# A change to a kernel

A Trainium2 kernel in Tile. Each change is traced through the code before it is run; then its result is given, and at the end why.

## The inputs

From the reference program:

~~~python
D_MODEL = 2048
BATCH = 1
SEQ = 512
DEPTH = 1
CHUNK = 64
N_META = 16
PAD_LEAD = CHUNK - N_META
EPS = 1e-6
SSD_HEADS = 32
SSD_HEAD_DIM = 64
D_SSD = SSD_HEADS * SSD_HEAD_DIM
SSD_GROUPS = 8
SSD_HEADS_PER_GROUP = SSD_HEADS // SSD_GROUPS
D_STATE = 128
CONV_WIDTH = 4
D_CONV = D_SSD + 2 * SSD_GROUPS * D_STATE
ATT_Q_HEADS = 16
ATT_KV_HEADS = 4
ATT_REP = ATT_Q_HEADS // ATT_KV_HEADS
ATT_HEAD_DIM = 64
D_ATT = ATT_Q_HEADS * ATT_HEAD_DIM
D_KV = ATT_KV_HEADS * ATT_HEAD_DIM
WINDOW = 128
WINDOW_CHUNKS = WINDOW // CHUNK
BAND = (WINDOW_CHUNKS + 1) * CHUNK
ROPE_THETA = 10000.0
D_MIX = D_SSD + D_ATT
D_IN_PROJ = D_SSD + D_CONV + SSD_HEADS + D_ATT + 2 * D_KV + D_ATT
kernel_name = "hymba_ssd_swa_sink_streaming_layer"
_drawn_inputs = setup_inputs
def setup_inputs(seed: int = 0) -> dict:
    key = jax.random.key(seed)
    ks = jax.random.split(key, 14)
    f32 = jnp.float32
    x = jax.random.normal(ks[0], (BATCH, SEQ, D_MODEL), f32)
    meta_tokens = jax.random.normal(ks[1], (N_META, D_MODEL), f32)
    norm_pre_w = 1.0 + 0.01 * jax.random.normal(ks[2], (DEPTH, D_MODEL), f32)
    w_in = jax.random.normal(ks[3], (DEPTH, D_MODEL, D_IN_PROJ), f32) * D_MODEL ** -0.5
    conv_w = jax.random.normal(ks[4], (DEPTH, CONV_WIDTH, D_CONV), f32) * CONV_WIDTH ** -0.5
    conv_b = 0.02 * jax.random.normal(ks[5], (DEPTH, D_CONV), f32)
    dt0 = jnp.exp(jax.random.uniform(ks[6], (DEPTH, SSD_HEADS), f32,
                                     minval=math.log(1e-3), maxval=math.log(1e-1)))
    dt_bias = dt0 + jnp.log(-jnp.expm1(-dt0))
    a_log = jnp.log(jax.random.uniform(ks[7], (DEPTH, SSD_HEADS), f32, minval=1.0, maxval=16.0))
    d_skip = 1.0 + 0.01 * jax.random.normal(ks[8], (DEPTH, SSD_HEADS), f32)
    ssd_norm_w = 1.0 + 0.01 * jax.random.normal(ks[9], (DEPTH, D_SSD), f32)
    attn_sinks = 0.5 * jax.random.normal(ks[10], (DEPTH, ATT_Q_HEADS), f32)
    w_out = jax.random.normal(ks[11], (DEPTH, D_MIX, D_MODEL), f32) * D_MIX ** -0.5
    norm_post_w = 1.0 + 0.01 * jax.random.normal(ks[12], (DEPTH, D_MODEL), f32)
    return {"x": x, "meta_tokens": meta_tokens, "norm_pre_w": norm_pre_w, "w_in": w_in,
            "conv_w": conv_w, "conv_b": conv_b, "dt_bias": dt_bias, "a_log": a_log,
            "d_skip": d_skip, "ssd_norm_w": ssd_norm_w, "attn_sinks": attn_sinks,
            "w_out": w_out, "norm_post_w": norm_post_w}
def setup_inputs(seed=0):
    import zlib
    import numpy as np
    out = dict(_drawn_inputs(seed))
    spreads = {}
    factors = {'norm_pre_w': 5.152,
     'd_skip': 64.0,
     'ssd_norm_w': 63.424,
     'attn_sinks': 8.0,
     'norm_post_w': 46.9,
     'conv_b': 8.0}
    for name, (base, spread) in spreads.items():
        noise = np.random.default_rng([zlib.crc32(name.encode()), seed]).standard_normal(out[name].shape)
        drawn = base * np.exp(spread * noise) if base else spread * noise
        out[name] = __import__('jax').numpy.asarray(drawn.astype(out[name].dtype))
    for name, factor in factors.items():
        out[name] = (out[name] * factor).astype(out[name].dtype)
    return out
~~~

## The kernel

This version passes the check below.

~~~python
from contextlib import ExitStack
import concourse.bass as bass
import concourse.tile as tile
from concourse import mybir
from concourse._compat import with_exitstack
F32 = mybir.dt.float32
F32R = mybir.dt.float32r
AF = mybir.ActivationFunctionType
ALU = mybir.AluOpType
AX = mybir.AxisListType
PSUM = bass.MemoryType.PSUM
DRAM = bass.MemoryType.DRAM
P = 128
D = 2048
NM = 16
S = 512
T = NM + S
NKT = D // P
NT = S // P
HB = NM + 256
NH = 32
EPS = 1e-6
N_TILES = 68
NKO = 24
NST = 2
C_ID, C_UC, C_MID, C_ONE, C_MSK, C_UM = 0, 128, 256, 384, 512, 640
C_COS, C_SIN = 656, 656 + T
C_TOT = 656 + 2 * T
P_CW, P_CB, P_NW, P_DS, P_SK, P_DTB, P_AL = 0, 128, 160, 176, 192, 200, 232
P_TOT = 264
@with_exitstack
def hybrid_layer(ctx, tc, x, meta, npre, w_in, w_dt, par, w_out, npost, cst, out):
    nc = tc.nc
    def sb(name, bufs=1, **kw):
        return tc.tile_pool(name=name, bufs=bufs, **kw)
    cpool = ctx.enter_context(sb("consts"))
    wpool = ctx.enter_context(sb("weights"))
    mapool = ctx.enter_context(sb("mix_att"))
    pj = ctx.enter_context(tc.tile_pool(name="pj", bufs=4, space=PSUM))
    wk = ctx.enter_context(tc.tile_pool(name="wk", bufs=4, space=PSUM))
    dpool = ctx.enter_context(tc.tile_pool(name="dram", bufs=1, space=DRAM))
    xpool = tc.alloc_tile_pool(name="xT", bufs=1)
    vpool = tc.alloc_tile_pool(name="conv", bufs=1)
    def bank(pool, name):
        return pool.tile([P, 512], F32, tag="b", name=name)
    kc = cpool.tile([P, C_COS], F32, name="kc")
    pr = cpool.tile([P, P_TOT], F32, name="pr")
    nc.scalar.dma_start(kc, cst[:, 0:C_COS])
    ident = kc[:, C_ID:C_ID + P]
    epsc = cpool.tile([P, 1], F32, name="epsc")
    nc.vector.memset(epsc, EPS)
    clock = [0.0]
    tasks = []
    def wake():
        while True:
            due = [t for t in tasks if t[0] <= clock[0]]
            if not due:
                return
            t = min(due, key=lambda v: v[0])
            tasks.remove(t)
            step(t[1])
    def step(gen):
        try:
            d = next(gen)
            tasks.append((clock[0] + d, gen))
        except StopIteration:
            pass
    def spawn(gen, delay=0.0):
        tasks.append((clock[0] + delay, gen))
    def tick(us):
        clock[0] += us
        wake()
    def pe(us):
        clock[0] += us
    NCI = 2 * N_TILES
    NCH = NCI + 4 * (NKO // 2)
    staged, ready = {}, {}
    nload, nsplit = [0], [0]
    def load(upto):
        while nload[0] < min(upto, NCH):
            n = nload[0]
            st = wpool.tile([P, 1024], F32, tag="st", bufs=NST, name=f"st{n}")
            if n < NCI:
                src = w_in[n // 2, :, 1024 * (n % 2):1024 * (n % 2 + 1)]
            else:
                src = w_out[(n - NCI) // (NKO // 2), (n - NCI) % (NKO // 2)]
            nc.sync.dma_start(st, src)
            staged[n] = st
            nload[0] += 1
    def split_w(upto):
        while nsplit[0] < min(upto, NCH):
            n = nsplit[0]
            st = staged.pop(n)
            hi = wpool.tile([P, 1024], F32R, tag="hi", bufs=3, name=f"hi{n}")
            lo = wpool.tile([P, 1024], F32R, tag="lo", bufs=3, name=f"lo{n}")
            nc.scalar.copy(hi, st)
            nc.vector.tensor_tensor(lo, st, hi.bitcast(F32), ALU.subtract)
            ready[n] = (hi, lo)
            nsplit[0] += 1
    def use(n):
        split_w(n + 3)
        load(n + 3 + NST)
        return ready.pop(n)
    xh = [None] * NKT
    xl = [None] * NKT
    for k in range(NKT):
        xh[k] = xpool.tile([P, T], F32R, name=f"xh{k}")
        xl[k] = xpool.tile([P, T], F32R, name=f"xl{k}")
    def k_step(pieces, wh, wl, k):
        for j, (wt, xt) in enumerate(((wh, xh), (wh, xl), (wl, xh))):
            for ps, a, b in pieces:
                nc.tensor.matmul(ps, wt, xt[k][:, a:b], start=(k == 0 and j == 0), stop=(k == NKT - 1 and j == 2))
    def banks(i, full):
        if full:
            return [(bank(pj, f"pa{i}")[:, 0:HB], 0, HB), (bank(pj, f"pb{i}")[:, 0:T - HB], HB, T)]
        return [(bank(pj, f"pa{i}"), NM, T)]
    wi = [0]
    def project(full, at=None):
        i = wi[0]
        wi[0] += 1
        pieces = banks(i, full)
        for h in range(2):
            hi, lo = use(2 * i + h)
            for kk in range(8):
                k_step(pieces, hi[:, kk * P:(kk + 1) * P], lo[:, kk * P:(kk + 1) * P], 8 * h + kk)
                if at is not None:
                    at(8 * h + kk)
                tick(0.675 if full else 0.648)
        return pieces
    dtT = cpool.tile([NH, T], F32, name="dtT")
    with sb("pro", side="right") as pp:
        nw = pp.tile([P, D], F32, name="nw")
        xts = {}
        for j in (1, 0, 2, 3, 4):
            r = P if j else NM
            xts[j] = pp.tile([P, D], F32, tag="x", bufs=5, name=f"x{j}")
            nc.sync.dma_start(xts[j][0:r], x[(j - 1) * P:j * P, :] if j else meta)
            if j == 0:
                nc.scalar.dma_start(nw, npre.partition_broadcast(P))
        wd = pp.tile([P, NKT * NH], F32, name="wd")
        nc.scalar.dma_start(wd, w_dt)
        nc.scalar.dma_start(pr, par)
        wdh = pp.tile([P, NKT, NH], F32R, name="wdh")
        wdl = pp.tile([P, NKT, NH], F32R, name="wdl")
        load(NST)
        def stats(j):
            r = P if j else NM
            xt = xts[j]
            junk = pp.tile([P, D], F32, tag="jk", bufs=1, name=f"jk{j}")
            ss = pp.tile([P, 2], F32, tag="ss", bufs=5, name=f"ss{j}")
            nc.scalar.activation(junk[0:r], xt[0:r], AF.Square, accum_out=ss[0:r, 0:1])
            nc.scalar.activation(ss[0:r, 1:2], ss[0:r, 0:1], AF.Sqrt, bias=epsc[0:r], scale=1.0 / D)
            nc.vector.reciprocal(ss[0:r, 1:2], ss[0:r, 1:2])
            nc.vector.scalar_tensor_tensor(xt[0:r], xt[0:r], ss[0:r, 1:2], nw[0:r], ALU.mult, ALU.mult)
        def turn(j):
            r = P if j else NM
            c0 = NM + (j - 1) * P if j else 0
            xt = xts[j]
            for q in range(4):
                tp = bank(wk, f"xt{j}_{q}")
                for kk in range(4):
                    k = 4 * q + kk
                    nc.tensor.transpose(tp[:, kk * P:kk * P + r], xt[0:r, k * P:(k + 1) * P], ident[0:r, 0:r])
                for kk in range(4):
                    k = 4 * q + kk
                    tv = tp[:, kk * P:kk * P + r]
                    nc.scalar.copy(xh[k][:, c0:c0 + r], tv)
                    nc.vector.tensor_tensor(xl[k][:, c0:c0 + r], tv, xh[k][:, c0:c0 + r].bitcast(F32), ALU.subtract)
        def dt_half(pd, half):
            a, b = ((0, HB), (HB, T))[half]
            for k in range(NKT):
                k_step([(pd, a, b)], wdh[:, k, :], wdl[:, k, :], k)
            nc.scalar.copy(dtT[:, a:b], pd)
        stats(1)
        stats(0)
        turn(1)
        stats(2)
        turn(0)
        turn(2)
        wdv = wd.rearrange("p (k c) -> p k c", c=NH)
        nc.scalar.copy(wdh, wdv)
        nc.vector.tensor_tensor(wdl, wdv, wdh.bitcast(F32), ALU.subtract)
        split_w(2)
        load(2 + NST)
        dt_half(bank(pj, "pdt0")[0:NH, 0:HB], 0)
        stats(3)
        pieces0 = banks(0, True)
        kt0 = [ready.pop(0), ready.pop(1)]
        for k in range(NKT):
            hi, lo = kt0[k // 8]
            kk = k % 8
            k_step(pieces0[0:1], hi[:, kk * P:(kk + 1) * P], lo[:, kk * P:(kk + 1) * P], k)
        turn(3)
        stats(4)
        turn(4)
        split_w(3)
        load(3 + NST)
        for k in range(NKT):
            hi, lo = kt0[k // 8]
            kk = k % 8
            k_step(pieces0[1:2], hi[:, kk * P:(kk + 1) * P], lo[:, kk * P:(kk + 1) * P], k)
        dt_half(bank(pj, "pdt1")[0:NH, 0:T - HB], 1)
        wi[0] = 1
    NJ = NT + 1
    W5 = NJ * NH
    dt = cpool.tile([P, NJ, NH], F32, name="dt")
    dtm = cpool.tile([NM, NH], F32, name="dtm")
    acs = cpool.tile([P, NT * NH], F32, name="acs")
    dte = cpool.tile([P, NT, NH], F32, name="dte")
    cdec = cpool.tile([P, NT * NH], F32, name="cdec")
    cw = cpool.tile([P, 32, 4], F32, name="cw")
    cb = cpool.tile([P, 32], F32, name="cb")
    hw = cpool.tile([P, 16], F32, name="hw")
    scr = dpool.tile([2, P, P], F32, name="scr")
    mix = [None] * NKO
    ap = tc.alloc_tile_pool(name="att", bufs=1, side="right", reuse_waits="tile")
    rt = ap.tile([P, 2 * T], F32, name="rt")
    nc.sync.dma_start(rt, cst[:, C_COS:C_TOT])
    cos, sin = rt[:, 0:T], rt[:, T:2 * T]
    def steps():
        sp = ap
        nc.vector.tensor_scalar(cw.rearrange("p a b -> p (a b)"), pr[:, P_CW:P_CW + P], 0.5, None, ALU.mult)
        nc.vector.tensor_scalar(cb, pr[:, P_CB:P_CB + 32], 0.5, None, ALU.mult)
        nc.vector.tensor_scalar(hw, pr[:, P_NW:P_NW + 16], 0.5, None, ALU.mult)
        tp = bank(wk, "dtp")
        for j in range(NT):
            nc.tensor.transpose(tp[:, j * NH:(j + 1) * NH], dtT[:, NM + j * P:NM + (j + 1) * P], ident[0:NH, 0:NH])
        nc.tensor.transpose(tp[0:NM, NT * NH:W5], dtT[:, 0:NM], ident[0:NH, 0:NH])
        pe(0.3)
        xr = sp.tile([P, NJ, NH], F32, name="xr")
        nc.vector.memset(xr, 0.0)
        bias = pr[:, P_DTB:P_DTB + NH]
        nc.vector.tensor_tensor(xr[:, 0:NT, :], tp[:, 0:NT * NH].rearrange("p (j h) -> p j h", h=NH),
                                bias.unsqueeze(1).to_broadcast([P, NT, NH]), ALU.add)
        nc.vector.tensor_tensor(xr[0:NM, NT, :], tp[0:NM, NT * NH:W5], bias[0:NM], ALU.add)
        u = sp.tile([P, NJ, NH], F32, name="u")
        w = sp.tile([P, NJ, NH], F32, name="w")
        lw = sp.tile([P, NJ, NH], F32, name="lw")
        ea = sp.tile([P, NH], F32, name="ea")
        nc.vector.scalar_tensor_tensor(u, xr, -1.0, xr, ALU.mult, ALU.min)
        nc.scalar.activation(u, u, AF.Exp)
        nc.scalar.activation(ea, pr[:, P_AL:P_AL + NH], AF.Exp)
        nc.vector.tensor_scalar(w, u, 1.0, None, ALU.add)
        nc.scalar.activation(lw, w, AF.Ln)
        nc.vector.scalar_tensor_tensor(u, w, -1.0, u, ALU.add, ALU.subtract)
        nc.vector.reciprocal(w, w)
        nc.vector.tensor_tensor(u, u, w, ALU.mult)
        nc.vector.tensor_tensor(lw, lw, u, ALU.subtract)
        nc.vector.scalar_tensor_tensor(dt, xr, 0.0, lw, ALU.max, ALU.add)
        da = sp.tile([P, NJ, NH], F32, name="da")
        nc.vector.scalar_tensor_tensor(da, dt, -1.0, ea.unsqueeze(1).to_broadcast([P, NJ, NH]), ALU.mult, ALU.mult)
        yield 14.0
        daf = da.rearrange("p j h -> p (j h)")
        cm = bank(wk, "cm")
        nc.tensor.matmul(cm[:, 0:P], kc[:, C_UC:C_UC + P], daf[:, 0:P], start=True, stop=True)
        nc.tensor.matmul(cm[:, P:2 * P], kc[:, C_MID:C_MID + P], daf[:, 0:P], start=True, stop=True)
        nc.tensor.matmul(cm[:, 2 * P:3 * P], kc[:, C_ONE:C_ONE + P], daf[:, 0:P], start=True, stop=True)
        nc.tensor.matmul(cm[0:NM, 3 * P:3 * P + NH], kc[0:NM, C_UM:C_UM + NM], daf[0:NM, P:W5], start=True, stop=True)
        pe(0.9)
        nc.vector.tensor_copy(acs, cm[:, 0:P])
        mid = sp.tile([P, P], F32, name="mid")
        nc.scalar.copy(mid, cm[:, P:2 * P])
        nc.scalar.activation(cdec, cm[:, 2 * P:3 * P], AF.Exp)
        en = sp.tile([P, P], F32, name="en")
        nc.vector.tensor_tensor(en, cm[:, 2 * P:3 * P], mid, ALU.subtract)
        nc.vector.tensor_tensor(en, en, acs, ALU.subtract)
        nc.scalar.activation(dte.rearrange("p j h -> p (j h)"), en, AF.Exp)
        nc.scalar.activation(dtm, cm[0:NM, 3 * P:3 * P + NH], AF.Exp)
        nc.vector.tensor_tensor(dtm, dtm, dt[0:NM, NT, :], ALU.mult)
        ec = sp.tile([P, P], F32, name="ec")
        nc.vector.tensor_tensor(ec, acs, mid, ALU.add)
        nc.scalar.activation(ec, ec, AF.Exp)
        yield 6.0
        tr = bank(wk, "tr")
        nc.tensor.transpose(tr[:, 0:P], acs, ident)
        nc.tensor.transpose(tr[:, P:2 * P], ec, ident)
        pe(0.25)
        rows = sp.tile([P, 2, P], F32, name="rows")
        nc.vector.tensor_copy(rows.rearrange("p a l -> p (a l)"), tr[:, 0:2 * P])
        yield 3.0
        nc.sync.dma_start(scr.rearrange("a r l -> r a l"), rows)
    kh = ap.tile([P, 4, T], F32R, name="kh")
    kl = ap.tile([P, 4, T], F32R, name="kl")
    vt = ap.tile([P, NT, 256], F32, name="vt")
    vm = ap.tile([NM, 256], F32, name="vm")
    pbuf = ap.tile([P, 8, 256], F32, name="pbuf")
    pbv = pbuf.rearrange("p (j c) k -> p j c k", c=2)
    nc.vector.memset(pbv[:, 0, 0, 80:144], 0.0)
    nc.vector.memset(pbv[:, 1:4, 0, 192:256], 0.0)
    nc.vector.memset(pbv[:, 1:4, 1, 0:64], 0.0)
    def rope(pieces, dst, name):
        base = pieces[0][1]
        for ps, a, b in pieces:
            n = b - a
            sw = ap.tile([P, 512], F32, tag="sw", bufs=1, name=f"sw{name}{a}")
            for r0, r1 in ((0, 32), (32, 0), (64, 96), (96, 64)):
                nc.scalar.copy(sw[r0:r0 + 32, 0:n], ps[r1:r1 + 32, :])
            d = dst[:, a - base:b - base]
            nc.vector.tensor_tensor(d, ps, cos[:, a:b], ALU.mult)
            nc.vector.tensor_tensor(sw[:, 0:n], sw[:, 0:n], sin[:, a:b], ALU.mult)
            nc.vector.tensor_tensor(d, d, sw[:, 0:n], ALU.add)
    def keys(t, pieces):
        kr = ap.tile([P, T], F32, tag="kr", bufs=1, name=f"kr{t}")
        rope(pieces, kr, f"k{t}")
        for hh in range(2):
            src = kr[64 * hh:64 * hh + 64, :]
            g = 2 * t + hh
            own = kh[64 * hh:64 * hh + 64, g, :]
            for half in (hh, 1 - hh):
                rows = slice(64 * half, 64 * half + 64)
                nc.scalar.activation(kh[rows, g, :], src, AF.Copy, scale=0.125)
            for half in range(2):
                rows = slice(64 * half, 64 * half + 64)
                nc.vector.scalar_tensor_tensor(kl[rows, g, :], src, 0.125, own.bitcast(F32),
                                               ALU.mult, ALU.subtract)
    def values(t, pieces):
        vv = ap.tile([P, T], F32, tag="kr", bufs=1, name=f"vv{t}")
        for ps, a, b in pieces:
            nc.scalar.copy(vv[:, a:b], ps)
        yield 2.5
        tp = bank(wk, f"vtp{t}")
        for j in range(NT):
            nc.tensor.transpose(tp[:, j * P:(j + 1) * P], vv[:, NM + j * P:NM + (j + 1) * P], ident)
        tq = bank(wk, f"vtq{t}")
        nc.tensor.transpose(tq[0:NM, 0:P], vv[:, 0:NM], ident)
        pe(0.5)
        nc.vector.tensor_copy(vt[:, :, t * P:(t + 1) * P], tp.rearrange("p (j c) -> p j c", c=P))
        nc.vector.tensor_copy(vm[:, t * P:(t + 1) * P], tq[0:NM, 0:P])
    keys(0, pieces0)
    spawn(steps(), 3.0)
    keys(1, project(True))
    spawn(values(0, project(True)))
    wake()
    spawn(values(1, project(True)))
    wake()
    gates = {}
    def attend(hp, pieces):
        kv = hp // 2
        qr = ap.tile([P, S], F32, tag="qr", bufs=1, name=f"qr{hp}")
        rope(pieces, qr, f"q{hp}")
        qs = ap.tile([P, 8, 2, 64], F32R, tag="qs", bufs=1, name=f"qs{hp}")
        for hh in range(2):
            own = slice(64 * hh, 64 * hh + 64)
            oth = slice(64 - 64 * hh, 128 - 64 * hh)
            qv = qr[own, :].rearrange("p (c t) -> p c t", t=64)
            nc.scalar.copy(qs[own, :, hh, :], qv)
            nc.vector.tensor_tensor(qs[oth, :, hh, :], qv, qs[own, :, hh, :].bitcast(F32), ALU.subtract)
        yield 8.0
        sink = pr[:, P_SK + hp:P_SK + hp + 1]
        mx = ap.tile([P, 8], F32, tag="mx", bufs=2, name=f"mx{hp}")
        ng = ap.tile([P, 8], F32, tag="ng", bufs=2, name=f"ng{hp}")
        sm = ap.tile([P, 8], F32, tag="sm", bufs=2, name=f"sm{hp}")
        es = ap.tile([P, 8], F32, tag="es", bufs=2, name=f"es{hp}")
        def span(i):
            if i < 2:
                return 0, (80, 144)[i], 0
            o = 64 * (i % 2)
            return o, o + 192, NM + (i // 2 - 1) * P + o
        for j in range(NT):
            sv = bank(wk, f"sc{hp}_{j}").rearrange("p (c k) -> p c k", c=2)
            for c in range(2):
                o0, o1, t0 = span(2 * j + c)
                lq = qs[:, 2 * j + c].rearrange("p h t -> p (h t)")
                nc.tensor.matmul(sv[:, c, o0:o1], lq, kh[:, kv, t0:t0 + o1 - o0], start=True, stop=False)
                nc.tensor.matmul(sv[:, c, o0:o1], lq, kl[:, kv, t0:t0 + o1 - o0], start=False, stop=True)
            pe(0.43)
            for i in (2 * j, 2 * j + 1):
                o0, o1, _ = span(i)
                nc.vector.tensor_reduce(mx[:, i:i + 1], sv[:, i % 2, o0:o1], AX.X, ALU.max)
            nc.vector.tensor_scalar(ng[:, 2 * j:2 * j + 2], mx[:, 2 * j:2 * j + 2], sink, -1.0, ALU.max, ALU.mult)
            for i in (2 * j, 2 * j + 1):
                o0, o1, _ = span(i)
                nc.scalar.activation(pbuf[:, i, o0:o1], sv[:, i % 2, o0:o1], AF.Exp, bias=ng[:, i:i + 1],
                                     accum_out=sm[:, i:i + 1])
        nc.scalar.activation(es, ng, AF.Exp, bias=sink)
        nc.vector.tensor_tensor(sm, sm, es, ALU.add)
        nc.vector.reciprocal(sm, sm)
        for i in range(8):
            o0, o1, _ = span(i)
            nc.vector.tensor_scalar(pbuf[:, i, o0:o1], pbuf[:, i, o0:o1], sm[:, i:i + 1], None, ALU.mult)
        yield 9.0
        pts = []
        tm = bank(wk, f"ptm{hp}")
        for sl in range(2):
            nc.tensor.transpose(tm[0:NM, sl * P:(sl + 1) * P], pbuf[:, sl, 0:16], ident)
        pm = ap.tile([NM, 2, 2, 64], F32, tag="pm", bufs=1, name=f"pm{hp}")
        nc.vector.tensor_copy(pm.rearrange("p a b c -> p (a b c)"), tm[0:NM, 0:2 * P])
        for kt in range(NT):
            nsl = 4 if kt < NT - 1 else 2
            tp = bank(wk, f"ptp{hp}_{kt}")
            for sl in range(nsl):
                i = 2 * kt + sl
                src = pbuf[:, i, 16:144] if i < 2 else (pbuf[:, i, 128:256] if sl < 2 else pbuf[:, i, 0:128])
                nc.tensor.transpose(tp[:, sl * P:(sl + 1) * P], src, ident)
            pe(0.11 * nsl)
            pt = ap.tile([P, 4, 2, 64], F32, tag="pt", bufs=4, name=f"pt{hp}_{kt}")
            nc.scalar.copy(pt.rearrange("p a b c -> p (a b c)")[:, 0:nsl * P], tp[:, 0:nsl * P])
            pts.append(pt)
            if kt % 2:
                yield 1.5
        yield 2.0
        av = bank(wk, f"av{hp}")
        for j in range(NT):
            terms = []
            for h in range(2):
                cs = slice(kv * 64, kv * 64 + 64)
                prev = (vm[:, cs], pm[:, :, h, :]) if j == 0 else (vt[:, j - 1, cs], pts[j - 1][:, 2:4, h, :])
                terms.append((prev, (vt[:, j, cs], pts[j][:, 0:2, h, :])))
            for s_ in range(2):
                for h in range(2):
                    lt, rh = terms[h][s_]
                    nc.tensor.matmul(av[h * 64:h * 64 + 64, j * P:(j + 1) * P], lt, rh,
                                     start=(s_ == 0), stop=(s_ == 1))
        pe(2.2)
        while hp not in gates:
            yield 1.0
        m = mapool.tile([P, S], F32, tag="m", bufs=8, name=f"ma{hp}")
        nc.vector.scalar_tensor_tensor(m, av, 0.5, gates[hp], ALU.mult, ALU.mult)
        mix[hp] = m
    for hp in range(8):
        spawn(attend(hp, project(False)))
        wake()
        gp = project(False)[0][0]
        gs = ap.tile([P, S], F32, tag="gs", bufs=2, name=f"gs{hp}")
        th = ap.tile([P, S], F32, tag="gt", bufs=1, name=f"gt{hp}")
        nc.scalar.activation(th, gp, AF.Tanh, scale=0.5)
        nc.vector.scalar_tensor_tensor(gs, th, 1.0, gp, ALU.add, ALU.mult)
        gates[hp] = gs
    ub = [vpool.tile([P, T + 3], F32, name=f"ub{i}") for i in range(2)]
    for t in ub:
        nc.vector.memset(t[:, 0:3], 0.0)
    nconv = [0]
    def conv(pieces, ct, tag, bufs):
        uu = ub[nconv[0] % 2]
        nconv[0] += 1
        for ps, a, b in pieces:
            nc.scalar.copy(uu[:, 3 + a:3 + b], ps)
        dst = vpool.tile([P, T], F32, tag=tag, bufs=bufs, name=f"cv{ct}")
        th = vpool.tile([P, T], F32, tag="th", bufs=1, name=f"ct{ct}")
        nc.vector.tensor_scalar(dst, uu[:, 3:3 + T], cw[:, ct, 3:4], cb[:, ct:ct + 1], ALU.mult, ALU.add)
        for tap in (2, 1, 0):
            nc.vector.scalar_tensor_tensor(dst, uu[:, tap:tap + T], cw[:, ct, tap:tap + 1], dst, ALU.mult, ALU.add)
        nc.scalar.activation(th, dst, AF.Tanh)
        nc.vector.scalar_tensor_tensor(dst, th, 1.0, dst, ALU.add, ALU.mult)
        return dst
    acsv = acs.rearrange("p (j h) -> p j h", h=NH)
    cdv = cdec.rearrange("p (j h) -> p j h", h=NH)
    scv = scr.rearrange("a (j h) l -> a h j l", h=NH)
    pools = {}
    def open_pools():
        ap.release()
        pools["y"] = tc.alloc_tile_pool(name="mix_y", bufs=1, side="right", reuse_waits="tile")
        pools["s"] = tc.alloc_tile_pool(name="ssd", bufs=1, side="right", reuse_waits="tile")
    grp = {}
    def cb_task(g, bT, cT):
        spool = pools["s"]
        cbp = bank(wk, f"cbp{g}")
        btp = bank(wk, f"btp{g}")
        bmp = bank(wk, f"bmp{g}")
        for j in range(NT):
            cs = slice(NM + j * P, NM + (j + 1) * P)
            nc.tensor.matmul(cbp[:, j * P:(j + 1) * P], bT[:, cs], cT[:, cs], start=True, stop=True)
        for j in range(NT):
            cs = slice(NM + j * P, NM + (j + 1) * P)
            nc.tensor.transpose(btp[:, j * P:(j + 1) * P], bT[:, cs], ident)
        nc.tensor.transpose(bmp[0:NM, 0:P], bT[:, 0:NM], ident)
        pe(1.4)
        cbm = spool.tile([P, NT, P], F32, tag="cbm", bufs=1, name=f"cbm{g}")
        nc.vector.tensor_tensor(cbm, cbp.rearrange("p (j l) -> p j l", l=P),
                                kc[:, C_MSK:C_MSK + P].unsqueeze(1).to_broadcast([P, NT, P]), ALU.mult)
        bt = spool.tile([P, NT, P], F32, tag="bt", bufs=1, name=f"bt{g}")
        nc.scalar.copy(bt.rearrange("p j n -> p (j n)"), btp)
        bm = spool.tile([NM, P], F32, tag="bm", bufs=1, name=f"bm{g}")
        nc.vector.tensor_copy(bm, bmp[0:NM, 0:P])
        grp[g] = (cbm, bt, bm)
        return
        yield
    rows_of, gate_of, unit = {}, {}, {}
    def row_task(u_):
        spool = pools["s"]
        h0 = 2 * u_
        ev = spool.tile([P, NT, P], F32, tag="ev", bufs=2, name=f"ev{u_}")
        rr = []
        for h in range(2):
            R = spool.tile([P, NT, P], F32, tag="R", bufs=3, name=f"R{u_}_{h}")
            nc.sync.dma_start(R, scv[0, h0 + h].partition_broadcast(P))
            nc.sync.dma_start(ev[64 * h:64 * h + 64], scv[1, h0 + h].partition_broadcast(64))
            rr.append(R)
        rows_of[u_] = (ev, rr)
        yield 5.0
        for h in range(2):
            R = rr[h]
            for j in range(NT):
                nc.vector.tensor_scalar(R[:, j, :], R[:, j, :], acsv[:, j, h0 + h:h0 + h + 1], 0.0,
                                        ALU.subtract, ALU.min)
            nc.scalar.activation(R, R, AF.Exp)
    def unit_task(u_, xs, cT):
        spool = pools["s"]
        g, ct = divmod(u_, 2)
        h0 = 2 * u_
        ev, mm = rows_of.pop(u_)
        cbm, bt, bm = grp[g]
        for h in range(2):
            nc.vector.tensor_tensor(mm[h], mm[h], cbm, ALU.mult)
        yield 5.0
        xp = bank(wk, f"xp{u_}")
        for j in range(NT):
            nc.tensor.transpose(xp[:, j * P:(j + 1) * P], xs[:, NM + j * P:NM + (j + 1) * P], ident)
        xm = bank(wk, f"xm{u_}")
        nc.tensor.transpose(xm[0:NM, 0:P], xs[:, 0:NM], ident)
        pe(0.55)
        xmd = spool.tile([NM, 2, 64], F32, tag="xmd", bufs=1, name=f"xmd{u_}")
        nc.vector.tensor_tensor(xmd, xm[0:NM, 0:P].rearrange("p (h c) -> p h c", c=64),
                                dtm[:, h0:h0 + 2].unsqueeze(2).to_broadcast([NM, 2, 64]), ALU.mult)
        xd = spool.tile([P, NT, 2, 64], F32, tag="xd", bufs=2, name=f"xd{u_}")
        nc.vector.tensor_tensor(xd, xp.rearrange("p (j h c) -> p j h c", h=2, c=64),
                                dt[:, 0:NT, h0:h0 + 2].unsqueeze(3).to_broadcast([P, NT, 2, 64]), ALU.mult)
        xe = spool.tile([P, NT - 1, 2, 64], F32, tag="xe", bufs=1, name=f"xe{u_}")
        nc.gpsimd.tensor_tensor(xe, xd[:, 0:NT - 1],
                                dte[:, 0:NT - 1, h0:h0 + 2].unsqueeze(3).to_broadcast([P, NT - 1, 2, 64]), ALU.mult)
        yield 3.0
        yd = bank(wk, f"yd{u_}")
        for j in range(NT):
            for h in range(2):
                nc.tensor.matmul(yd[64 * h:64 * h + 64, j * P:(j + 1) * P], xd[:, j, h, :], mm[h][:, j, :],
                                 start=True, stop=True)
        pe(1.1)
        yy = spool.tile([P, S], F32, tag="yy", bufs=2, name=f"yy{u_}")
        nc.vector.scalar_tensor_tensor(yy, xs[:, NM:T], pr[:, P_DS + u_:P_DS + u_ + 1], yd, ALU.mult, ALU.add)
        yield 1.5
        stp = bank(wk, f"stp{u_}")
        nc.tensor.matmul(stp[:, 0:P], bm, xmd.rearrange("p h c -> p (h c)"), start=True, stop=True)
        for j in range(NT - 1):
            nc.tensor.matmul(stp[:, (j + 1) * P:(j + 2) * P], bt[:, j, :],
                             xe[:, j].rearrange("p h c -> p (h c)"), start=True, stop=True)
        pe(0.9)
        st = spool.tile([P, NT, 2, 64], F32, tag="sta", bufs=1, name=f"sta{u_}")
        spv = stp.rearrange("p (j h c) -> p j h c", h=2, c=64)
        nc.vector.tensor_copy(st[:, 0], spv[:, 0])
        for j in range(NT - 1):
            for h in range(2):
                nc.vector.scalar_tensor_tensor(st[:, j + 1, h, :], st[:, j, h, :], cdv[:, j, h0 + h:h0 + h + 1],
                                               spv[:, j + 1, h, :], ALU.mult, ALU.add)
        yield 4.5
        yo = bank(wk, f"yo{u_}")
        for j in range(NT):
            nc.tensor.matmul(yo[:, j * P:(j + 1) * P], st[:, j].rearrange("p h c -> p (h c)"),
                             cT[:, NM + j * P:NM + (j + 1) * P], start=True, stop=True)
        pe(0.9)
        evf = ev.rearrange("p j l -> p (j l)")
        nc.vector.tensor_tensor(evf, yo, evf, ALU.mult)
        nc.vector.tensor_tensor(yy, yy, evf, ALU.add)
        while u_ not in gate_of:
            yield 0.7
        nc.vector.tensor_tensor(yy, yy, gate_of.pop(u_), ALU.mult)
        sq = spool.tile([P, S], F32, tag="sq", bufs=2, name=f"sq{u_}")
        nc.scalar.activation(sq, yy, AF.Square, scale=0.5)
        unit[u_] = (yy, sq)
        if ct == 0:
            return
        y0, sq0 = unit.pop(u_ - 1)
        nc.vector.tensor_tensor(sq0, sq0, sq, ALU.add)
        yield 3.0
        msp = bank(wk, f"ms{g}")
        nc.tensor.matmul(msp, kc[:, C_ONE:C_ONE + P], sq0, start=True, stop=True)
        pe(0.9)
        nc.scalar.activation(sq, msp, AF.Sqrt, bias=epsc, scale=1.0 / 256)
        nc.vector.reciprocal(sq, sq)
        for v, yt in ((u_ - 1, y0), (u_, yy)):
            m = pools["y"].tile([P, S], F32, tag="m", bufs=16, name=f"my{v}")
            nc.vector.scalar_tensor_tensor(m, yt, hw[:, v:v + 1], sq, ALU.mult, ALU.mult)
            mix[8 + v] = m
    def splitting(ks):
        for k in ks:
            mh[k] = o_pool(k).tile([P, S], F32R, name=f"mh{k}")
            ml[k] = o_pool(k).tile([P, S], F32R, name=f"ml{k}")
            nc.scalar.copy(mh[k], mix[k])
            nc.vector.tensor_tensor(ml[k], mix[k], mh[k].bitcast(F32), ALU.subtract)
    for g in range(8):
        cT = conv(project(True), 24 + g, "cT", 2)
        if g == 0:
            while any(True for _ in tasks):
                clock[0] = min(t[0] for t in tasks)
                wake()
            open_pools()
        bT = conv(project(True), 16 + g, "bT", 2)
        spawn(cb_task(g, bT, cT), 6.5)
        for ct in range(2):
            u_ = 2 * g + ct
            spawn(row_task(u_), 3.0)
            xs = conv(project(True), u_, "xs", 2)
            spawn(unit_task(u_, xs, cT), 0.0)
            wake()
            zp = project(False)[0][0]
            th = vpool.tile([P, T], F32, tag="th", bufs=1, name=f"zt{u_}")
            nc.scalar.activation(th[:, 0:S], zp, AF.Tanh, scale=0.5)
            zs = pools["s"].tile([P, S], F32, tag="zs", bufs=1, name=f"zs{u_}")
            nc.vector.scalar_tensor_tensor(zs, th[:, 0:S], 1.0, zp, ALU.add, ALU.mult)
            gate_of[u_] = zs
    assert wi[0] == N_TILES
    mh, ml = [None] * NKO, [None] * NKO
    vpool.release()
    xpool.release()
    o1 = ctx.enter_context(sb("o1", reuse_waits="tile"))
    o2 = []
    xr = [None] * NT
    def o_pool(k):
        if k < 16:
            return o1
        if not o2:
            assert not tasks
            pools["s"].release()
            o2.append(tc.alloc_tile_pool(name="o2", bufs=1, side="right", reuse_waits="tile"))
        return o2[0]
    npw = o1.tile([P, D], F32, name="npw") if False else None
    ot = {}
    splitting([0, 1])
    ssq = None
    for b in range(4):
        pool = wk if b % 2 else pj
        pss = [bank(pool, f"po{b}_{t}") for t in range(NT)]
        for c in range(NKO // 2):
            hi, lo = use(NCI + b * (NKO // 2) + c)
            if b == 0 and 2 * c + 3 < NKO:
                splitting([2 * c + 2, 2 * c + 3])
            if b == 0 and c == NKO // 2 - 1:
                npw = o1.tile([P, D], F32, name="npw")
                ssq = o1.tile([P, NT, 4], F32, name="ssq")
                nc.sync.dma_start(npw, npost.partition_broadcast(P))
            seq = [(kk, t) for kk in range(2) for t in range(NT)]
            if c == NKO // 2 - 1:
                seq = [(kk, t) for t in range(NT) for kk in range(2)]
            for kk, t in seq:
                k = 2 * c + kk
                cs = slice(t * P, (t + 1) * P)
                wh, wl = hi[:, kk * 512:(kk + 1) * 512], lo[:, kk * 512:(kk + 1) * 512]
                for i, (a, w_) in enumerate(((mh, wh), (mh, wl), (ml, wh))):
                    nc.tensor.matmul(pss[t], a[k][:, cs], w_, start=(k == 0 and i == 0), stop=(k == NKO - 1 and i == 2))
                tick(0.648)
        for t in range(NT):
            mp, nb = (mapool, 8) if b < 2 else (pools["y"], 16)
            o = mp.tile([P, S], F32, tag="m", bufs=nb, name=f"o{b}_{t}")
            jk = o1.tile([P, S], F32, tag="jk", bufs=1, name=f"ojk{b}_{t}")
            nc.scalar.activation(jk, pss[t], AF.Square, accum_out=ssq[:, t, b:b + 1])
            nc.vector.tensor_tensor(o, pss[t], npw[:, b * 512:(b + 1) * 512], ALU.mult)
            ot[b, t] = o
        if b == 2:
            for t in range(NT):
                if t < 1:
                    xr[t] = o1.tile([P, D], F32, name=f"xr{t}")
                    nc.sync.dma_start(xr[t], x[t * P:(t + 1) * P, :])
                    xr[t] = [xr[t][:, b2 * 512:(b2 + 1) * 512] for b2 in range(4)]
                elif t < 3:
                    xr[t] = []
                    for b2 in range(4):
                        xq = pools["y"].tile([P, S], F32, tag="m", bufs=16, name=f"xr{t}_{b2}")
                        nc.sync.dma_start(xq, x[t * P:(t + 1) * P, b2 * 512:(b2 + 1) * 512])
                        xr[t].append(xq)
    xr[3] = []
    for b2 in range(2):
        xq = wpool.tile([P, 1024], F32, tag="st", bufs=NST, name=f"xr3_{b2}")
        nc.sync.dma_start(xq, x[3 * P:, b2 * 1024:(b2 + 1) * 1024])
        xr[3] += [xq[:, 0:512], xq[:, 512:1024]]
    for t in range(NT):
        rs = o1.tile([P, 2], F32, tag="ors", bufs=4, name=f"ors{t}")
        nc.vector.tensor_reduce(rs[:, 0:1], ssq[:, t, :], AX.X, ALU.add)
        nc.scalar.activation(rs[:, 1:2], rs[:, 0:1], AF.Sqrt, bias=epsc, scale=1.0 / D)
        nc.vector.reciprocal(rs[:, 1:2], rs[:, 1:2])
        for b in range(4):
            nc.vector.scalar_tensor_tensor(ot[b, t], ot[b, t], rs[:, 1:2], xr[t][b], ALU.mult, ALU.add)
            nc.sync.dma_start(out[t * P:(t + 1) * P, b * 512:(b + 1) * 512], ot[b, t])
    o2[0].release()
    pools["y"].release()
def _constants():
    import numpy as np
    c = np.zeros((P, C_TOT), np.float32)
    i = np.arange(P)
    c[:, C_ID:C_ID + P] = np.eye(P)
    before = (i < 64).astype(np.float32)
    c[:, C_UC:C_UC + P] = (i[:, None] <= i[None, :]).astype(np.float32) - before[:, None]
    c[:, C_MID:C_MID + P] = before[:, None]
    c[:, C_ONE:C_ONE + P] = 1.0
    c[:, C_MSK:C_MSK + P] = i[:, None] <= i[None, :]
    c[:NM, C_UM:C_UM + NM] = i[:NM, None] > i[None, :NM]
    inv = (10000.0 ** (-np.arange(32, dtype=np.float64) / 32)).astype(np.float32)
    ang = (np.arange(T, dtype=np.float32)[None, :] * inv[:, None]).astype(np.float64)
    sgn = np.where((i // 32) % 2 == 0, -1.0, 1.0)
    c[:, C_COS:C_COS + T] = np.cos(ang)[i % 32]
    c[:, C_SIN:C_SIN + T] = np.sin(ang)[i % 32] * sgn[:, None]
    return c
def kernel(**inputs):
    import numpy as np
    import concourse.bacc as bacc
    from concourse.bass_utils import run_bass_kernel_spmd
    a = {k: np.asarray(v) for k, v in inputs.items()}
    w = a["w_in"][0]
    cols = [np.arange(7200 + 128 * t, 7328 + 128 * t) for t in range(4)]
    for hp in range(8):
        cols.append(np.arange(6176 + 128 * hp, 6304 + 128 * hp))
        cols.append(np.arange(7712 + 128 * hp, 7840 + 128 * hp))
    for g in range(8):
        cols.append(np.arange(2048 + 3072 + 128 * g, 2048 + 3072 + 128 * (g + 1)))
        cols.append(np.arange(2048 + 2048 + 128 * g, 2048 + 2048 + 128 * (g + 1)))
        for ct in range(2):
            u = 2 * g + ct
            cols.append(np.arange(2048 + 128 * u, 2048 + 128 * (u + 1)))
            cols.append(np.arange(128 * u, 128 * (u + 1)))
    wv = w.reshape(NKT, P, -1)
    w_in = np.stack([wv[:, :, c[0]:c[-1] + 1].transpose(1, 0, 2).reshape(P, NKT * P) for c in cols])
    w_dt = wv[:, :, 6144:6176].transpose(1, 0, 2).reshape(P, NKT * NH)
    order = list(range(16, 24)) + list(range(16))
    w_out = a["w_out"][0].reshape(NKO, P, 4, 512)[order].reshape(NKO // 2, 2, P, 4, 512)
    w_out = w_out.transpose(3, 0, 2, 1, 4).reshape(4, NKO // 2, P, 1024)
    par = np.concatenate([
        a["conv_w"][0].reshape(4, 32, P).transpose(2, 1, 0).reshape(P, P),
        a["conv_b"][0].reshape(32, P).T,
        a["ssd_norm_w"][0].reshape(16, P).T,
        np.repeat(a["d_skip"][0], 64).reshape(16, P).T,
        np.repeat(a["attn_sinks"][0], 64).reshape(8, P).T,
        np.broadcast_to(a["dt_bias"][0], (P, NH)),
        np.broadcast_to(a["a_log"][0], (P, NH)),
    ], axis=1)
    arrs = {"x": a["x"][0], "meta": a["meta_tokens"], "npre": a["norm_pre_w"][0], "w_in": w_in, "w_dt": w_dt,
            "par": par, "w_out": w_out, "npost": a["norm_post_w"][0], "cst": _constants()}
    nc = bacc.Bacc("TRN2", target_bir_lowering=False, num_devices=1)
    arrays, args = {}, []
    for name, v in arrs.items():
        v = np.ascontiguousarray(v)
        arrays[f"in_{name}"] = v
        args.append(nc.dram_tensor(f"in_{name}", v.shape, mybir.dt.from_np(v.dtype), kind="ExternalInput").ap())
    args.append(nc.dram_tensor("out_0", (S, D), F32, kind="ExternalOutput").ap())
    with tile.TileContext(nc) as tc:
        hybrid_layer(tc, *args)
    r = run_bass_kernel_spmd(nc, [arrays], core_ids=[0])
    return r.results[0]["out_0"].reshape(1, S, D)
~~~

## The check

Each version is built for the chip and then run in the instruction-level simulator with its race detector on. The run must end, and the outputs must be finite and agree with the reference within bounds. A version can fail by a data race, a semaphore race, a deadlock, NaN or inf, wrong values, a read of memory that it has not written, or a refusal by the build. The simulator fills memory that was never written with NaN and refuses most reads of bytes that still belong to an earlier tile. Tile gives a tile its slot at its first write; tiles of one tag take their slots in the order in which the code first writes them, while other ready work may be reordered; a deadlock over slots is found when the kernel is built. The race detector takes semaphore waits and drains, with what follows from them, as order. Queue order serves between TensorE's matmuls and transposes, except in the row-tile case below; on another engine it does not order a compute instruction's write after an earlier compute instruction's read, whatever the distance. It also counts as data races, when nothing orders them, two engines on one PSUM bank and 32-partition quadrant, reads included; two matmuls from different row tiles of one tiling mode into one bank and quadrant; and two Pool instructions in which different Q7 cores both read or both write the same 16 partitions, the cores being counted from each operand's start partition. A wait on an engine's compute instruction covers its earlier compute instructions. Most reads of SBUF or PSUM bytes last written under another tensor's name are refused, padding included.

## Change 1, to the kernel above

~~~diff
--- before.py
+++ after.py
@@ -43,10 +43,10 @@
     vpool = tc.alloc_tile_pool(name="conv", bufs=1)
     def bank(pool, name):
         return pool.tile([P, 512], F32, tag="b", name=name)
+    ident = cpool.tile([P, P], F32, name="ident")
+    nc.sync.dma_start(ident, cst[:, C_ID:C_ID + P])
     kc = cpool.tile([P, C_COS], F32, name="kc")
     pr = cpool.tile([P, P_TOT], F32, name="pr")
-    nc.scalar.dma_start(kc, cst[:, 0:C_COS])
-    ident = kc[:, C_ID:C_ID + P]
     epsc = cpool.tile([P, 1], F32, name="epsc")
     nc.vector.memset(epsc, EPS)
     clock = [0.0]
@@ -101,11 +101,12 @@
         split_w(n + 3)
         load(n + 3 + NST)
         return ready.pop(n)
-    xh = [None] * NKT
-    xl = [None] * NKT
-    for k in range(NKT):
-        xh[k] = xpool.tile([P, T], F32R, name=f"xh{k}")
-        xl[k] = xpool.tile([P, T], F32R, name=f"xl{k}")
+    xhg, xlg = [], []
+    for q in range(4):
+        xhg.append(xpool.tile([P, 4, T], F32R, name=f"xh{q}"))
+        xlg.append(xpool.tile([P, 4, T], F32R, name=f"xl{q}"))
+    xh = [xhg[k // 4][:, k % 4, :] for k in range(NKT)]
+    xl = [xlg[k // 4][:, k % 4, :] for k in range(NKT)]
     def k_step(pieces, wh, wl, k):
         for j, (wt, xt) in enumerate(((wh, xh), (wh, xl), (wl, xh))):
             for ps, a, b in pieces:
@@ -129,29 +130,36 @@
         return pieces
     dtT = cpool.tile([NH, T], F32, name="dtT")
     with sb("pro", side="right") as pp:
+        nwr = pp.tile([1, D], F32, name="nwr")
+        nc.scalar.dma_start(nwr, npre.unsqueeze(0))
+        one = pp.tile([1, P], F32, name="one")
+        nc.vector.memset(one, 1.0)
         nw = pp.tile([P, D], F32, name="nw")
+        wd = pp.tile([P, NKT * NH], F32, name="wd")
+        wdh = pp.tile([P, NKT, 2 * NH], F32R, name="wdh")
+        ss = [pp.tile([P, 2], F32, name=f"ss{j}") for j in range(NT + 1)]
+        nc.scalar.activation(ss[4][:, 0:1], epsc, AF.Sqrt)
         xts = {}
-        for j in (1, 0, 2, 3, 4):
+        for j in range(NT + 1):
             r = P if j else NM
-            xts[j] = pp.tile([P, D], F32, tag="x", bufs=5, name=f"x{j}")
+            xts[j] = pp.tile([P, D], F32, tag="x", bufs=4, name=f"x{j}")
+            if j == 4:
+                nc.sync.dma_start(pr, par)
+                nc.sync.dma_start(kc, cst[:, 0:C_COS])
             nc.sync.dma_start(xts[j][0:r], x[(j - 1) * P:j * P, :] if j else meta)
-            if j == 0:
-                nc.scalar.dma_start(nw, npre.partition_broadcast(P))
-        wd = pp.tile([P, NKT * NH], F32, name="wd")
-        nc.scalar.dma_start(wd, w_dt)
-        nc.scalar.dma_start(pr, par)
-        wdh = pp.tile([P, NKT, NH], F32R, name="wdh")
-        wdl = pp.tile([P, NKT, NH], F32R, name="wdl")
-        load(NST)
+            if j == 2:
+                nc.sync.dma_start(wd, w_dt)
+            if j == 3:
+                load(NST)
         def stats(j):
             r = P if j else NM
+            junk = pp.tile([P, D], F32, tag="jk", bufs=1, name=f"jk{j}")
+            nc.scalar.activation(junk[0:r], xts[j][0:r], AF.Square, accum_out=ss[j][0:r, 0:1])
+            nc.scalar.activation(ss[j][0:r, 1:2], ss[j][0:r, 0:1], AF.Sqrt, bias=epsc[0:r], scale=1.0 / D)
+            nc.vector.reciprocal(ss[j][0:r, 1:2], ss[j][0:r, 1:2])
+        def norm(j):
             xt = xts[j]
-            junk = pp.tile([P, D], F32, tag="jk", bufs=1, name=f"jk{j}")
-            ss = pp.tile([P, 2], F32, tag="ss", bufs=5, name=f"ss{j}")
-            nc.scalar.activation(junk[0:r], xt[0:r], AF.Square, accum_out=ss[0:r, 0:1])
-            nc.scalar.activation(ss[0:r, 1:2], ss[0:r, 0:1], AF.Sqrt, bias=epsc[0:r], scale=1.0 / D)
-            nc.vector.reciprocal(ss[0:r, 1:2], ss[0:r, 1:2])
-            nc.vector.scalar_tensor_tensor(xt[0:r], xt[0:r], ss[0:r, 1:2], nw[0:r], ALU.mult, ALU.mult)
+            nc.vector.scalar_tensor_tensor(xt, xt, ss[j][:, 1:2], nw, ALU.mult, ALU.mult)
         def turn(j):
             r = P if j else NM
             c0 = NM + (j - 1) * P if j else 0
@@ -161,45 +169,59 @@
                 for kk in range(4):
                     k = 4 * q + kk
                     nc.tensor.transpose(tp[:, kk * P:kk * P + r], xt[0:r, k * P:(k + 1) * P], ident[0:r, 0:r])
-                for kk in range(4):
-                    k = 4 * q + kk
-                    tv = tp[:, kk * P:kk * P + r]
-                    nc.scalar.copy(xh[k][:, c0:c0 + r], tv)
-                    nc.vector.tensor_tensor(xl[k][:, c0:c0 + r], tv, xh[k][:, c0:c0 + r].bitcast(F32), ALU.subtract)
-        def dt_half(pd, half):
+                tv = tp.rearrange("p (k t) -> p k t", t=P)[:, :, 0:r]
+                dh = xhg[q][:, :, c0:c0 + r]
+                nc.scalar.copy(dh, tv)
+                nc.vector.tensor_tensor(xlg[q][:, :, c0:c0 + r], tv, dh.bitcast(F32), ALU.subtract)
+        def dt_half(half):
             a, b = ((0, HB), (HB, T))[half]
+            pd = bank(pj, f"pdt{half}")[0:2 * NH, 0:b - a]
             for k in range(NKT):
-                k_step([(pd, a, b)], wdh[:, k, :], wdl[:, k, :], k)
-            nc.scalar.copy(dtT[:, a:b], pd)
-        stats(1)
-        stats(0)
+                nc.tensor.matmul(pd, wdh[:, k, :], xh[k][:, a:b], start=(k == 0), stop=False)
+                nc.tensor.matmul(pd[0:NH], wdh[:, k, 0:NH], xl[k][:, a:b], start=False, stop=(k == NKT - 1))
+            nc.scalar.copy(dtT[:, a:b], pd[NH:2 * NH])
+            nc.vector.tensor_tensor(dtT[:, a:b], dtT[:, a:b], pd[0:NH], ALU.add)
+        def k_half(half):
+            for k in range(NKT):
+                hi, lo = kt0[k // 8]
+                kk = k % 8
+                k_step(pieces0[half:half + 1], hi[:, kk * P:(kk + 1) * P], lo[:, kk * P:(kk + 1) * P], k)
+        for q in range(4):
+            bp = bank(pj, f"nwp{q}")
+            nc.tensor.matmul(bp, one, nwr[:, q * 512:(q + 1) * 512], start=True, stop=True)
+            nc.scalar.copy(nw[:, q * 512:(q + 1) * 512], bp)
+            if q == 0:
+                stats(0)
+            if q == 1:
+                stats(1)
+        x0 = xts[0][0:NM]
+        nc.gpsimd.tensor_scalar(x0, x0, ss[0][0:NM, 1:2], None, ALU.mult)
+        nc.gpsimd.tensor_tensor(x0, x0, nw[0:NM], ALU.mult)
+        norm(1)
+        stats(2)
+        norm(2)
         turn(1)
-        stats(2)
         turn(0)
+        stats(3)
         turn(2)
         wdv = wd.rearrange("p (k c) -> p k c", c=NH)
-        nc.scalar.copy(wdh, wdv)
-        nc.vector.tensor_tensor(wdl, wdv, wdh.bitcast(F32), ALU.subtract)
+        nc.scalar.copy(wdh[:, :, 0:NH], wdv)
+        nc.vector.tensor_tensor(wdh[:, :, NH:2 * NH], wdv, wdh[:, :, 0:NH].bitcast(F32), ALU.subtract)
+        norm(3)
         split_w(2)
         load(2 + NST)
-        dt_half(bank(pj, "pdt0")[0:NH, 0:HB], 0)
-        stats(3)
+        dt_half(0)
+        stats(4)
+        turn(3)
+        norm(4)
         pieces0 = banks(0, True)
         kt0 = [ready.pop(0), ready.pop(1)]
-        for k in range(NKT):
-            hi, lo = kt0[k // 8]
-            kk = k % 8
-            k_step(pieces0[0:1], hi[:, kk * P:(kk + 1) * P], lo[:, kk * P:(kk + 1) * P], k)
-        turn(3)
-        stats(4)
+        k_half(0)
         turn(4)
         split_w(3)
         load(3 + NST)
-        for k in range(NKT):
-            hi, lo = kt0[k // 8]
-            kk = k % 8
-            k_step(pieces0[1:2], hi[:, kk * P:(kk + 1) * P], lo[:, kk * P:(kk + 1) * P], k)
-        dt_half(bank(pj, "pdt1")[0:NH, 0:T - HB], 1)
+        k_half(1)
+        dt_half(1)
         wi[0] = 1
     NJ = NT + 1
     W5 = NJ * NH
@@ -217,8 +239,10 @@
     rt = ap.tile([P, 2 * T], F32, name="rt")
     nc.sync.dma_start(rt, cst[:, C_COS:C_TOT])
     cos, sin = rt[:, 0:T], rt[:, T:2 * T]
+    ones = cpool.tile([P, P], F32R, name="ones")
     def steps():
         sp = ap
+        nc.vector.tensor_copy(ones, kc[:, C_ONE:C_ONE + P])
         nc.vector.tensor_scalar(cw.rearrange("p a b -> p (a b)"), pr[:, P_CW:P_CW + P], 0.5, None, ALU.mult)
         nc.vector.tensor_scalar(cb, pr[:, P_CB:P_CB + 32], 0.5, None, ALU.mult)
         nc.vector.tensor_scalar(hw, pr[:, P_NW:P_NW + 16], 0.5, None, ALU.mult)
@@ -317,7 +341,7 @@
         vv = ap.tile([P, T], F32, tag="kr", bufs=1, name=f"vv{t}")
         for ps, a, b in pieces:
             nc.scalar.copy(vv[:, a:b], ps)
-        yield 2.5
+        yield 3.5
         tp = bank(wk, f"vtp{t}")
         for j in range(NT):
             nc.tensor.transpose(tp[:, j * P:(j + 1) * P], vv[:, NM + j * P:NM + (j + 1) * P], ident)
@@ -345,7 +369,7 @@
             qv = qr[own, :].rearrange("p (c t) -> p c t", t=64)
             nc.scalar.copy(qs[own, :, hh, :], qv)
             nc.vector.tensor_tensor(qs[oth, :, hh, :], qv, qs[own, :, hh, :].bitcast(F32), ALU.subtract)
-        yield 8.0
+        yield 9.0
         sink = pr[:, P_SK + hp:P_SK + hp + 1]
         mx = ap.tile([P, 8], F32, tag="mx", bufs=2, name=f"mx{hp}")
         ng = ap.tile([P, 8], F32, tag="ng", bufs=2, name=f"ng{hp}")
@@ -502,7 +526,7 @@
         cbm, bt, bm = grp[g]
         for h in range(2):
             nc.vector.tensor_tensor(mm[h], mm[h], cbm, ALU.mult)
-        yield 5.0
+        yield 6.5
         xp = bank(wk, f"xp{u_}")
         for j in range(NT):
             nc.tensor.transpose(xp[:, j * P:(j + 1) * P], xs[:, NM + j * P:NM + (j + 1) * P], ident)
@@ -560,10 +584,14 @@
             return
         y0, sq0 = unit.pop(u_ - 1)
         nc.vector.tensor_tensor(sq0, sq0, sq, ALU.add)
-        yield 3.0
+        sh = spool.tile([P, 2, S], F32R, tag="sh", bufs=1, name=f"sh{g}")
+        nc.scalar.copy(sh[:, 0], sq0)
+        nc.vector.tensor_tensor(sh[:, 1], sq0, sh[:, 0].bitcast(F32), ALU.subtract)
+        yield 6.0
         msp = bank(wk, f"ms{g}")
-        nc.tensor.matmul(msp, kc[:, C_ONE:C_ONE + P], sq0, start=True, stop=True)
-        pe(0.9)
+        nc.tensor.matmul(msp, ones, sh[:, 0], start=True, stop=False)
+        nc.tensor.matmul(msp, ones, sh[:, 1], start=False, stop=True)
+        pe(0.45)
         nc.scalar.activation(sq, msp, AF.Sqrt, bias=epsc, scale=1.0 / 256)
         nc.vector.reciprocal(sq, sq)
         for v, yt in ((u_ - 1, y0), (u_, yy)):
~~~

### Trace

1. Hunks in order.
   - `ident` becomes its own `cpool` tile, loaded on sync. `kc` is loaded later, also on sync.
   - `xh`/`xl` become eight `[P, 4, T]` F32R tiles with views.
   - Prologue: adds `nwr`, `one`, a double-width `wdh` and five `ss` tiles. Tag `x` goes from 5 to 4 slots, and the loads are reordered.
   - `stats` is split into `stats` and `norm`.
   - `turn` evacuates a bank in one copy and one subtract.
   - `dt_half` uses a 64-row PSUM result. `k_half` is new, and `nw` is built by matmul.
   - `ones` (F32R) is added to `cpool`.
   - Yields change: 2.5→3.5, 8→9, 5→6.5, 3→6.
   - Tag `sh` `[P, 2, S]` is added to the `ssd` pool, and the mean-square matmul is split in two.

2. `ident` and `kc`. Every transpose reads the new `ident`, written whole by its own DMA. `kc` is first read in `steps()`, after the prologue in code. Both writers exist, so this closes.

3. Grouped x. `xh[k] = xhg[k // 4][:, k % 4, :]`: k=0 is group 0 row 0, k=7 is group 1 row 3, k=15 is group 3 row 3. In `turn(0)`, r=16: the transposes write `tp[:, kk*128 : kk*128+16]`, and `tv` reads `[:, :, 0:16]`, exactly those columns. The destination is columns 0:16. `turn(4)` writes 400:528. The subtract has one PSUM input and one SBUF input, which is legal.

4. `nw` by matmul. K=1, `one` is `[1,128]`, `nwr` pieces are `[1,512]`, and each output is one whole bank with start=True. Four `pj` banks are used and ScalarE copies each out. All 2048 columns exist before the x0 product and `norm(1)`.

5. Does the fifth x tile deadlock? x4's DMA needs a free slot of tag `x`, for example x0's. x0's readers are `stats(0)`, two Pool instructions and `turn(0)`. These need `ident`, `nw` and wk banks, none of which depends on x4. `st0` and `st1` are loaded before x4. Other ready work may pass the blocked DMA, so there is no cycle.

6. Pool instructions on x0: start partition 0, 16 partitions, core 0 for every operand, and SBUF only. The second reads what the first wrote, with a tracked dependency. No conflict arises.

7. `dt_half`. `wdh[:, k, :]` is 64 columns: hi in 0:32, lo in 32:64. The first matmul (k=0, start) clears quadrants 0 and 1 of the bank and writes both. `wdh[:, k, 0:NH]` times `xl` then adds into quadrant 0. Rows 0:32 hold hi·xh + hi·xl and rows 32:64 hold lo·xh. The ScalarE copy moves 32:64 to 0:32 and VectorE adds the rest. Does quadrant 1, which never sees stop=True, matter? The Trainium skill's PSUM page says the last flag has no observable effect and that a synchronised read of a partial sum is allowed. Values agree with the three-term form.

8. `ss[4]` is written by the early Sqrt and overwritten by `stats(4)`. The `stats` order 0,1,2,3,4 uses one `jk` slot in turn. Each `norm` comes after its `stats`.

9. Yields. A full projection is 16 × 0.675 = 10.8, the other 16 × 0.648 = 10.37. Unit u: 6.5+0.55+3 puts `yd` near 10.1 to 10.9. `row_task(u+1)` starts at least 3 later, so `R` with three slots has its readers traced. The last unit's first `yy` comes at the 16th tick (10.92 against due 10.68), just inside the z projection. The later `cT` read already falls after `vpool.release()` in the passing timing (5+0.55+3+1.1+1.5+0.9+4.5 = 16.55). `assert not tasks` is reached about 36 into the output stage; unit 15 ends about 15 in. This holds.

10. Mean square. `ones` and both halves of `sh` are F32R, with whole writers, one bank and start then stop. `sq0`'s last reader now comes before the yield. The arithmetic is sound.

11. SBUF, left side, bytes per partition.
   - `cpool`: 2624+1056+32+2112+640+128+4·512+128+64 = 8832; `ident` and `ones` add 1024, giving 9856.
   - `wpool`: 8·4096 = 32768. `mapool`: 8·2048 = 16384.
   - `xpool`: 32·2112 = 67584, unchanged by the grouping.
   - `vpool`: 2·2124 + 7·2112 = 19032.
   - Left total: 145624.

12. Right side in the prologue: nwr 8192, one 512, nw 8192, wd 2048, wdh 4096, ss 160, x 32768, jk 8192 = 64160. The total is 209784. The `att` pool: constants and scratch 10112, kh/kl 16896, vt/vm 5120, pbuf 8192, sw/kr/qr/qs 10304, small 256, pm 1024, pt 8192, gs/gt 6144 = 66240. The total is 211864. The skill's SBUF page gives 224 KiB less a 16 KiB scratch, 208 KiB = 212992. Both fit; `att` has 1128 bytes to spare.

13. Right side in the SSD stage. `mix_y`: 16·2048 = 32768. `ssd` before the change: cbm 2048, bt 2048, bm 512, ev 4096, R 6144, xmd 512, xd 4096, xe 1536, yy 4096, sta 2048, sq 4096, zs 2048 = 33280. The old total is 144600+32768+33280 = 210648, which fits with 2344 bytes left. The change adds 1024 in `cpool` and `sh` = 2·512·4 = 4096, so the new total is 145624+32768+37376 = 215768. That is 2776 above 212992.

14. Is anything free at that point? `xpool` and `vpool` are released only after the last group, `mapool` holds the eight attention results, and `y` is opened before `s`. `ap` is already released and not counted. No tag shrank in this stage; only `x` in the closed prologue pool did. The excess stands.

15. Weighing. The prologue rewrite, the PSUM use and the timing all close. The SSD stage asks for 5120 bytes more where 2344 were left, a shortage met while the kernel is built, before any run. The forecast is a refusal for lack of space; the doubt is the exact usable limit, which the page gives as approximate.

Verdict before the run: the build refuses it (chance of passing: 15 in 100).

### Result

The version was refused by the build.

~~~text
ValueError: Not enough space for pool "ssd" with 36.5 kb per partition, max_allocated=0 in MemoryType.SB. There was 33.59375 kb per partition left
  Pool allocated at kernel.py:477
  line 761, in kernel: hybrid_layer(tc, *args)
~~~

## Trying a fix

Step 13 found it: pool "ssd" asks 36.5 kb, its 37376 bytes with `sh`, but 33.59375 kb (34400 bytes) is left, so 2976 are missing. A repair must drop that much while keeping both halves. Tag `xd` has two 2048-byte slots, idle when `sh` lives.

~~~diff
--- before.py
+++ after.py
@@ -585,11 +585,12 @@
         y0, sq0 = unit.pop(u_ - 1)
         nc.vector.tensor_tensor(sq0, sq0, sq, ALU.add)
-        sh = spool.tile([P, 2, S], F32R, tag="sh", bufs=1, name=f"sh{g}")
-        nc.scalar.copy(sh[:, 0], sq0)
-        nc.vector.tensor_tensor(sh[:, 1], sq0, sh[:, 0].bitcast(F32), ALU.subtract)
+        sh = spool.tile([P, S], F32R, tag="xd", bufs=2, name=f"sh{g}")
+        sl = spool.tile([P, S], F32R, tag="xd", bufs=2, name=f"sl{g}")
+        nc.scalar.copy(sh, sq0)
+        nc.vector.tensor_tensor(sl, sq0, sh.bitcast(F32), ALU.subtract)
         yield 6.0
         msp = bank(wk, f"ms{g}")
-        nc.tensor.matmul(msp, ones, sh[:, 0], start=True, stop=False)
-        nc.tensor.matmul(msp, ones, sh[:, 1], start=False, stop=True)
+        nc.tensor.matmul(msp, ones, sh, start=True, stop=False)
+        nc.tensor.matmul(msp, ones, sl, start=False, stop=True)
         pe(0.45)
         nc.scalar.activation(sq, msp, AF.Sqrt, bias=epsc, scale=1.0 / 256)
~~~

The pool falls to 33280 bytes, 1120 below the space left. Both `xd` tiles of the group have had their last readers, the `xe` product and the `yd` matmuls, in earlier steps of the units, and the next `xd` follows three projections later, so no slot cycle arises. Remaining risks are F32R and F32 tiles sharing a tag, and a fault of the rewritten prologue, such as the open group in `dt_half`, which the build refusal hid. A pass is more likely than not. Chance of passing: 77 in 100.

The patched version stopped with an error in the simulator.

~~~text
RuntimeError: Attempt to read from psum tensor pdt0_257 but that data is in the middle of an accumulation group. 
~~~

### A second try, on top of the first

The build now passes, so the space fault of pool "ssd" is gone and a second one it hid shows. The message names the tensor `pdt0_257`, the bank of `dt_half(0)`. The wide matmul over rows 0:64 opens the group at k=0 but always has stop=False. Only `pd[0:NH]`, rows 0:32, gets stop=True, from the last narrow matmul. Rows 32:64 stay open, and `nc.scalar.copy(dtT[:, a:b], pd[NH:2 * NH])` reads them first. The change's line with `stop=False` on the wide matmul set it off. Step 7 had seen the missing stop and let it pass. A repair has to close all 64 rows by the last matmul, so the wide one must come last at k=15. It must stay first at k=0, since its start covers both halves. `pdt1` comes from the same function and is mended with it.

~~~diff
--- before.py
+++ after.py
@@ -178,6 +178,9 @@
             pd = bank(pj, f"pdt{half}")[0:2 * NH, 0:b - a]
             for k in range(NKT):
-                nc.tensor.matmul(pd, wdh[:, k, :], xh[k][:, a:b], start=(k == 0), stop=False)
-                nc.tensor.matmul(pd[0:NH], wdh[:, k, 0:NH], xl[k][:, a:b], start=False, stop=(k == NKT - 1))
+                mms = [(pd, wdh[:, k, :], xh), (pd[0:NH], wdh[:, k, 0:NH], xl)]
+                if k:
+                    mms.reverse()
+                for ps, wt, xt in mms:
+                    nc.tensor.matmul(ps, wt, xt[k][:, a:b], start=(k == 0 and xt is xh), stop=(k == NKT - 1 and xt is xh))
             nc.scalar.copy(dtT[:, a:b], pd[NH:2 * NH])
             nc.vector.tensor_tensor(dtT[:, a:b], dtT[:, a:b], pd[0:NH], ALU.add)
~~~

The final wide matmul now carries stop=True over all 64 rows and every column of the half, after both narrow and wide terms were added, so both reads find a closed group. The count stays at 32 matmuls per half, the same terms are summed, and no space is added. What remains is a later fault not reached so far, such as the shared `xd` slots; a pass is likely. Chance of passing: 82 in 100.

The patched version passed the check.

The first try's run shows that its hunk alone gets past the build, and the last run confirms both hunks together; the second hunk was not run alone, and the patched version was not run on a chip. The first hunk cures the shortage of space and keeps the change. The second hunk only quiets the check: the last flag has no observable effect on the hardware, as step 7 says, and the same terms are summed with or without it. "so the wide one must come last at k=15" is more than the runs show. `sh` and `sl` have no slots of their own and take turns with the `xd` tiles. The identity columns in `kc` are another place to save space, but their 512 bytes alone would not cover the 2976 missing.

## Why change 1 failed

Two rules decide the case. The first is a sum: every pool live when `open_pools` allocates `ssd` counts. Besides `sh`, change 1 adds 1024 bytes in `cpool`: `ident` and `ones`, while `kc` stays `[P, C_COS]` and still holds both sets of columns. Before the change 35424 bytes were left for a pool of 33280, which protected these lines. At that point `ap` is already released, but `consts`, `weights`, `mix_att`, `xT`, `conv` and `mix_y` are all live.

The second is the simulator's: in this kernel a PSUM read is refused while the rows and columns it reads belong to a group whose matmuls on those rows have not carried stop=True. A stop on an output of rows 0:32 does not close rows 32:64. Before the change each `dt_half` matmul wrote the same 32 rows, so the last stop in `k_step` closed all of them.

On a chip. The build refuses this version, so no program exists and nothing reaches a chip.

The trace in hindsight. The forecast of a refusal was right, for the right cause. Step 13 decided it; its 37376 bytes are exactly what the pool asks.

Step 11 is false in `vpool`: "2·2124" leaves out the padding to 32 bytes; 2·2144 gives 19072, and a left total of 145664, not 145624.

The remaining space in steps 12 and 13 is therefore off. "1128 bytes to spare" is about 928 by the message's figures, "2344 bytes left" is 2144, and "2776 above" is 2976. Padding explains 40 of the 200 bytes; the other 160 lie in the approximate 208 KiB limit.

Step 7 took what the hardware allows, a last flag without effect and a synchronised read of a partial sum, as enough for the check, and the simulator refused that read. So "The prologue rewrite, the PSUM use and the timing all close" in step 15 is false for the PSUM use. Step 9 partly rested on the passing code's timing for the late `cT` read; the patched version passed with the changed yields, so the check does not object to it.

To carry over. When a change adds a constant tile or a pool tag, sum each stage's live pools in padded bytes, including constants now held twice. A shrunken tag in a prologue pool that has closed gives nothing back to a later stage. When matmuls of different heights share a group, check that every row that is read has been closed by a stop: what the hardware tolerates is not yet what the check accepts.
